# A change to a kernel

A Trainium2 kernel in raw Bass. Each change is traced through the code before it is run; then its result is given, and at the end why.

## The inputs

From the reference program:

~~~python
D_MODEL = 1024
BATCH = 1
SEQ = 128
DEPTH = 2
DEC_BATCH = 1
DEC_SEQ = 512
PAST_LEN = 128
GRID_W = 64
D_SSM = 1024
HEAD_DIM_SSM = 64
N_HEADS_SSM = D_SSM // HEAD_DIM_SSM
N_GROUPS_SSM = 4
D_STATE = 128
D_CONV = 5
SSD_CHUNK = 128
CONV_DIM = D_SSM + 2 * N_GROUPS_SSM * D_STATE
D_GMLP = 1024
N_GROUPS_GMLP = 8
GMLP_GROUP_DIM = D_GMLP // N_GROUPS_GMLP
GMLP_CHUNK = 128
IN_SIZES = (CONV_DIM, D_SSM, 2 * N_HEADS_SSM, D_GMLP, D_GMLP, D_GMLP, D_MODEL, D_MODEL)
D_IN = CONV_DIM + D_SSM + 2 * N_HEADS_SSM + 3 * D_GMLP + 2 * D_MODEL
EPS = 1e-6
kernel_name = 'hybrid_ssd_gmlp_diffusion_step'
_drawn_inputs = setup_inputs
def setup_inputs(seed: int = 0) -> dict:
    key = jax.random.key(seed)
    ks = jax.random.split(key, 24)
    nrm = jax.random.normal
    f32 = jnp.float32
    dt_lo = CONV_DIM + D_SSM
    dt_hi = dt_lo + 2 * N_HEADS_SSM
    w_in = nrm(ks[5], (DEPTH, D_MODEL, D_IN), f32) * D_MODEL ** -0.5
    w_in = w_in.at[:, :, dt_lo:dt_hi].multiply(0.1)
    dt_init = jnp.exp(jax.random.uniform(ks[8], (DEPTH, 2, N_HEADS_SSM), f32,
                                         np.log(1e-3), np.log(1e-1)))
    dt_bias = dt_init + jnp.log(-jnp.expm1(-dt_init))
    return {
        'x_prompt': nrm(ks[0], (BATCH, SEQ, D_MODEL), f32),
        'x_sample': nrm(ks[1], (DEC_BATCH, DEC_SEQ, D_MODEL), f32),
        'state_ssm': 0.5 * nrm(ks[2], (DEC_BATCH, DEPTH, 2, N_HEADS_SSM, HEAD_DIM_SSM, D_STATE), f32),
        'c': nrm(ks[3], (DEC_BATCH, D_MODEL), f32),
        'c_ctx': nrm(ks[4], (D_MODEL,), f32),
        'w_ada': nrm(ks[6], (DEPTH, D_MODEL, 3 * D_MODEL), f32) * 0.5 * D_MODEL ** -0.5,
        'b_ada': 0.01 * nrm(ks[7], (DEPTH, 3 * D_MODEL), f32),
        'norm_w': 1.0 + 0.1 * nrm(ks[9], (DEPTH, D_MODEL), f32),
        'w_in': w_in,
        'conv_w': nrm(ks[10], (DEPTH, D_CONV, CONV_DIM), f32) * D_CONV ** -0.5,
        'conv_b': 0.01 * nrm(ks[11], (DEPTH, CONV_DIM), f32),
        'dt_bias': dt_bias,
        'a_log': jnp.log(jax.random.uniform(ks[12], (DEPTH, 2, N_HEADS_SSM), f32, 1.0, 16.0)),
        'd_skip': 1.0 + 0.1 * nrm(ks[13], (DEPTH, N_HEADS_SSM), f32),
        'ssm_norm_w': 1.0 + 0.1 * nrm(ks[14], (DEPTH, D_SSM), f32),
        'w_out_m': nrm(ks[15], (DEPTH, D_SSM, D_MODEL), f32) * D_SSM ** -0.5,
        'sgu_ln_w': 1.0 + 0.1 * nrm(ks[16], (DEPTH, D_GMLP), f32),
        'sgu_ln_b': 0.1 * nrm(ks[17], (DEPTH, D_GMLP), f32),
        'w_sp': nrm(ks[18], (DEPTH, N_GROUPS_GMLP, GMLP_CHUNK, GMLP_CHUNK), f32) * GMLP_CHUNK ** -0.5,
        'b_sp': 1.0 + 0.1 * nrm(ks[19], (DEPTH, N_GROUPS_GMLP, GMLP_CHUNK), f32),
        'w_out_g': nrm(ks[20], (DEPTH, D_GMLP, D_MODEL), f32) * D_GMLP ** -0.5,
        'w_out': nrm(ks[21], (DEPTH, D_MODEL, D_MODEL), f32) * D_MODEL ** -0.5,
        'final_norm_w': 1.0 + 0.1 * nrm(ks[22], (D_MODEL,), f32),
    }
def setup_inputs(seed=0):
    import zlib
    import numpy as np
    out = dict(_drawn_inputs(seed))
    spreads = {}
    factors = {'conv_b': 2.886,
     'd_skip': 12.576,
     'sgu_ln_w': 5.518,
     'sgu_ln_b': 4.897,
     'b_sp': 5.325,
     'ssm_norm_w': 2.768}
    for name, (base, spread) in spreads.items():
        noise = np.random.default_rng([zlib.crc32(name.encode()), seed]).standard_normal(out[name].shape)
        drawn = base * np.exp(spread * noise) if base else spread * noise
        out[name] = __import__('jax').numpy.asarray(drawn.astype(out[name].dtype))
    for name, factor in factors.items():
        out[name] = (out[name] * factor).astype(out[name].dtype)
    return out
~~~

## The kernel

This version passes the check below. Parts that the changes do not touch are left out, as marked.

~~~python
from contextlib import ExitStack
import concourse.bass as bass
from concourse import mybir
P = 128
DEPTH, DM = 2, 1024
KC = DM // P
CTX, LAT = 128, 512
TOK = CTX + LAT
HALF = TOK // 2
GW, GH = 64, LAT // 64
NCH = TOK // P
NH, HD, NG = 16, 64, 4
# ... lines 13 to 20 left out
NCONV = 16
EPS = 1e-6
NT = NCONV + 8 + 16 + 8 + 32 + 8
N_TILES = 1 + NT
# ... lines 25 to 28 left out
T_UZ, T_G, T_ZM, T_M, T_OUT = 24, 40, 56, 64, 80
GLM_AT = (T_M, T_M + 1) + tuple(T_M + 2 * j for j in range(2, 8))
OM_AT = (T_M + 2, T_M + 3) + tuple(T_M + 2 * j + 1 for j in range(2, 8))
RAWT = NRAW = 3
DTG = 4
WQ = 4
KS = [k + KC // 2 * half for k in range(KC // 2) for half in (0, 1)]
def accumulator_uses():
# ... lines 37 to 40 left out
    for L in range(DEPTH):
        for p in range(NT):
            t = L * NT + p
# ... lines 44 to 54 left out
def weight_at(p):
# ... lines 56 to 59 left out
    if p >= T_OUT or p < T_G:
        return 1 + p
    if p >= T_M:
        return 51 + 4 * GLM_AT.index(p) if p in GLM_AT else 52 + 4 * OM_AT.index(p)
    if p >= T_ZM:
        return 41 + p - T_ZM
    return 49 + 4 * ((p - T_G) // 2) + (p - T_G) % 2
# ... lines 67 to 73 left out
NU = len(A_UNITS)
A_AT = [(18 + a, 2) for a in range(7)] + [(25 + a // 3, 2 + 3 * (a % 3)) for a in range(14)]
X_AT = [(p + 2, 4) for p in CONV_AT[8:14]] + [(24, 3), (24, 6)]
V_BANK = (1, 1, 3, 1)
PBB_AT = (26, 8)
SP_AT = [(29, 4), (30, 4), (31, 4), (33, 4), (35, 4), (37, 4), (38, 6), (39, 6)]
B_AT = [divmod(8 * T_G + 6 * b, 8) for b in range(NU + 2)]
B_AT = [(T_G - 2, 4), (T_G - 1, 8)] + [(p, k + 1) for p, k in B_AT[2:]]
STANDS = sorted([(at, "a", n) for n, at in enumerate(A_AT)] + [(at, "x", n) for n, at in enumerate(X_AT)]
                + [(PBB_AT, "pbb", 0)]
                + [(at, "sp", n) for n, at in enumerate(SP_AT)] + [(at, "b", n) for n, at in enumerate(B_AT)])
def stands(p):
    return [(at[1], what, n) for at, what, n in STANDS if at[0] == p]
JOBS_FIRST = [(0, q, h) for h in (0, 1) for q in (1, 0)]
NF = len(JOBS_FIRST)
JOBS_LATER = [(0, 2, 0), (0, 2, 1)] + [(1, q, h) for q in (1, 0, 2) for h in (0, 1)]
ADA_AT = [[T_ZM + 3, T_ZM + 5, T_ZM + 7] + [T_M + n for n in range(17)] + [T_OUT + n + 1 for n in range(4)],
          [T_M + n + 1 for n in range(8)]]
ADA_BASE = (0, 24)
JOB_AT = [{T_M + 2: 1, T_M + 6: 2, T_M + 10: 3, T_M + 14: 4, T_OUT + 1: 5, T_OUT + 5: 6}, {T_M + 6: 7, T_M + 10: 8}]
SUMS_AT = {T_OUT: 5, T_OUT + 4: 6}
def ada_step(L, p):
    return ADA_BASE[L] + ADA_AT[L].index(p + 1) if p + 1 in ADA_AT[L] else None
# ... lines 97 to 102 stand in the diff
    out = [(8 * (T_UZ + n + 1) + 1, "uz", n) for n in range(1, 16, 2)]
    out += [(8 * (T_G + 2 * j + 2) + 1, "og", j) for j in range(8)]
    out += [(8 * p + k, "a", n) for n, (p, k) in enumerate(A_AT) if 9 <= n < NU]
    out += [(8 * 25 + 3 + 3 * c, "bn", c) for c in range(NCH)] + [(8 * 26 + 7.5, "var", 0), (8 * 27 + 5, "rv", 0),
                                                                             (8 * 27 + 1.5, "pbb", 0)]
    out += [(8 * 27 + 6 + 3 * c, "ln", c) for c in range(NCH)] + [(8 * (30 + i) + 1.5, "scan", i) for i in range(6)]
    for j, (p, k) in enumerate(SP_AT):
        out += [(8 * p + k + 4, "sp", j), (8 * p + k + 7, "yglo", j)]
    out += [(8 * p + k, "b", n) for n, (p, k) in enumerate(B_AT)]
    return [(what, n) for at, what, n in sorted(out)]
class Chain:
    def __init__(self, eng, sem):
        self.eng, self.sem, self.n = eng, sem, 0
    def mark(self, ins):
        ins.then_inc(self.sem, 1)
        self.n += 1
        return self.n
    def wait(self, n=None):
        self.eng.wait_ge(self.sem, self.n if n is None else n)
    def link(self, ins):
        self.mark(ins)
        self.wait()
def build(nc, xT, wts, wada, cT, bada, normw, finalw, ssmw, convw, dtb, alog, dskip, lnw, lnb,
# ... lines 126 to 148 left out
    w_st = new("w_st", [P, 2, KC * P])
    w_hi = new("w_hi", [P, 2, KC * P], F32R)
    w_lo = new("w_lo", [P, 2, KC * P], F32R)
# ... lines 152 to 224 left out
    ssmw_sb = new("ssmw_sb", [P, DEPTH, KC])
    convw_sb = new("convw_sb", [P, DEPTH, NCONV, TAPS + 1])
    dtb_sb = new("dtb_sb", [P, DEPTH])
    ea = new("ea", [32, DEPTH])
    ea_diag = new("ea_diag", [32, DEPTH, 32])
    ea_bc = new("ea_bc", [P, DEPTH, 32])
    dskip_sb = new("dskip_sb", [P, DEPTH, NH])
    lnw_sb = new("lnw_sb", [P, DEPTH, KC])
    bst = new("bst", [P, NCH, 12])
    mv = new("mv", [P, NCH, 2])
    rv = new("rv", [P, NCH, 1])
    rst = new("rst", [P, 2, NCH])
    eps_sb = new("eps_sb", [P, 1])
    warm = new("warm", [P, 1])
    lnb_sb = new("lnb_sb", [P, KC])
    bsh = new("bsh", [P, RAWT + 1, 2])
    sel = new("sel", [P, 32])
    acc = [ctx.enter_context(nc.psum_tensor(f"acc{i}", [P, 2, 512], F32)) for i in range(2)]
    X = [ctx.enter_context(nc.psum_tensor(f"X{i}", [P, 512], F32)) for i in range(4)]
# ... lines 244 to 250 stand in the diff
    x_stored, out_done, wsp_in = sem("x_stored"), sem("out_done"), sem("wsp_in")
    st_in, st_stored = sem("st_in"), sem("st_stored")
    ada_in = [sem("ada_in0"), sem("ada_in1")]
    ada_used, ada_mm = sem("ada_used"), sem("ada_mm")
    pre_in = [sem(f"pre_in{i}") for i in range(2 * NF)]
    row_mm, row_out, job_read = sem("row_mm"), sem("row_out"), sem("job_read")
    c_in, ct_ready, sc_ready = sem("c_in"), sem("ct_ready"), sem("sc_ready")
    sq_ready, sq_used, ssq_ready, stat_ready = sem("sq_ready"), sem("sq_used"), sem("ssq_ready"), sem("stat_ready")
    root_ready, rstd_ready, rbc_ready = sem("root_ready"), sem("rstd_ready"), sem("rbc_ready")
    hpre_ready, hhi_ready, h_ready = sem("hpre_ready"), sem("hhi_ready"), sem("h_ready")
    dte_arg, dte_ready = sem("dte_arg"), sem("dte_ready")
    dtu_ready, dtl_ready = sem("dtu_ready"), sem("dtl_ready")
    ea_ready, diag_ready, ea_mm = sem("ea_ready"), sem("diag_ready"), sem("ea_mm")
    tmT_ready, tm_ready, cum_mm = sem("tmT_ready"), sem("tm_ready"), sem("cum_mm")
    cum_stored, cum_in = sem("cum_stored"), [sem("cum_in0"), sem("cum_in1")]
    cumT_mm, cum_ready, ex_arg, ex_ready = sem("cumT_mm"), sem("cum_ready"), sem("ex_arg"), sem("ex_ready")
    pads_ready, cv_ready, cvt_ready, conv_done = sem("pads_ready"), sem("cv_ready"), sem("cvt_ready"), sem("conv_done")
    tp_ready, tp_out, ln_ready = sem("tp_ready"), sem("tp_out"), sem("ln_ready")
    bt_mm, bt_ready, xw_ready, s_mm, s_out = sem("bt_mm"), sem("bt_ready"), sem("xw_ready"), sem("s_mm"), sem("s_out")
# ... lines 270 to 285 left out
    exr_ready, ex_stored, ex_in = sem("exr_ready"), sem("ex_stored"), [sem("ex_in0"), sem("ex_in1")]
    xf_stored, xf_in = [sem("xf_stored0"), sem("xf_stored1")], [sem("xf_in0"), sem("xf_in1")]
    fin_ready, mga_in, fw_ready = sem("fin_ready"), sem("mga_in"), sem("fw_ready")
    mga_out = [sem("mga_out0"), sem("mga_out1")]
    s_act, s_dve, s_pool = sem("s_act"), sem("s_dve"), sem("s_pool")
    def ada_first(n):
        return ada_pre[:, n, :, :] if n < 4 * NF - 1 else ada_st[:, 0, :, :]
    def job_rows(n):
        return acc[n][:, 0, :] if n < 2 else X[2][:, :]
    def acc_of(t):
        return acc[ACC_USES[t][0]]
    def f(ap):
        return ap.bitcast(F32)
    def chunk_off(c):
        return 0 if c == 0 else LAT0 + P * (c - 1)
    def xcols(pair, c):
        return pair[1][:, 0:P] if c == 0 else pair[0][:, P * (c - 1):P * c]
    def sq_base(n):
        return 7 * n - max(n - 1, 0) // 2
    def evacuated(eng, t):
# ... lines 306 to 311 stand in the diff
        part, (k0, k1) = [(part, ks) for part in range(len(LAST)) for ks in LAST_KS[part]][n]
        rows = slice(P * LAST[part][0], P * LAST[part][1])
        eng.dma_start(yT[:, k0:k1, rows], xr[:, k0:k1, rows]).then_inc(out_done, 16)
    block = ctx.enter_context(nc.Block())
    @block.sync
    def _(sp):
        def weight(t, slot):
            L, p = divmod(t, NT)
            at = L * (N_TILES) + weight_at(p)
            dst, src = w_st[:, slot, :], wts[at, :, :]
            if p in V_AT:
                n, half = KC * P // 2, V_AT.index(p) % 2
                dst = dst.rearrange("p (t n) -> p t n", t=2)
                src = wts[at - half:at - half + 2, :, n * half:n * (half + 1)].rearrange("t p n -> p t n")
            sp.dma_start(dst, src).then_inc(w_landed[slot], 16)
        def ada(n):
            if n >= 2:
                sp.wait_ge(ada_used, n - 1)
            L, q, hf = JOBS_LATER[n // 4]
            sp.dma_start(ada_st[:, n % 2, :, :], wada[L, q, hf, n % 4, :, :, :]).then_inc(ada_in[n % 2], 16)
# ... lines 332 to 334 left out
        def load_consts():
            for dst, src in ((convw_sb, convw), (dtb_sb, dtb), (finalw_sb, finalw), (ssmw_sb, ssmw),
                             (dskip_sb, dskip), (lnw_sb, lnw)):
                dst = dst[0:32] if dst is dtb_sb else dst[:]
                sp.dma_start(dst, src).then_inc(consts_in, 16)
# ... lines 340 to 353 left out
        for t in range(2, DEPTH * NT):
            L, p = divmod(t, NT)
            sp.wait_ge(w_split, WQ * (t - 1))
            weight(t, t % 2)
            j = (p - T_G - 5) // 2
            if 0 <= j < KC and p == T_G + 2 * j + 5:
                evacuated(sp, L * NT + T_G + 2 * j + 1)
                sp.dma_start(mga_dram[:, j, :], c_buf[(1, 4)[j % 2]][:, :]).then_inc(mga_out[j % 2], 16)
            if p == T_ZM + 1:
                sp.wait_ge(tile_done, L * NT + T_ZM)
# ... lines 364 to 367 left out
            if p == T_ZM + 5:
                sp.wait_ge(tile_done, L * NT + T_ZM)
# ... lines 370 to 372 left out
            if L < DEPTH - 1 and p == T_OUT + 3:
                evacuated(sp, L * NT + OM_AT[KC - 1])
                dt_weight(L + 1)
            for i in range(len(ADA_AT[L])):
                if p == (ADA_AT[L][i - 2] + 3 if i >= 2 else T_ZM + 3):
                    if i == 0:
                        sp.wait_ge(y_out, NU * (L + 1))
                    ada(ADA_BASE[L] + i)
        for n in (0, 1, 2, 3, 4, 6, 8):
            sp.wait_ge(fin_ready, n + 1)
            store_y(sp, n)
        sp.wait_ge(out_done, 16 * sum(len(ks) for ks in LAST_KS))
        sp.wait_ge(st_stored, 32 * NG * DEPTH)
        sp.wait_ge(x_stored, 16)
    @block.gpsimd
    def _(pool):
        own = Chain(pool, s_pool)
        nc.gpsimd.memset(tri[:, :, :], 1.0)
        nc.gpsimd.memset(maskb[:, :], 1.0)
        nc.gpsimd.memset(ident[:, :], 0.0)
        nc.gpsimd.memset(ones[:, :], 1.0)
        own.link(nc.gpsimd.memset(eps_sb[:, :], EPS))
        for d in range(2):
            nc.gpsimd.affine_select(out=tri[:, d, :], in_=tri[:, d, :], compare_op=ALU.is_ge, fill=0.0,
                                    base=-d, pattern=[[1, P]], channel_multiplier=-1)
        nc.gpsimd.affine_select(out=maskb[:, :], in_=maskb[:, :], compare_op=ALU.is_ge, fill=0.0,
# ... lines 399 to 411 stand in the diff
            pool.wait_ge(s_pool, n)
            nc.gpsimd.tensor_tensor(quarter(w_lo, slot, q), quarter(w_st, slot, q), f(quarter(w_hi, slot, q)),
# ... lines 414 to 420 stand in the diff
                    split_hi(slot, q + 1)
# ... lines 422 to 433 stand in the diff
        def acc_ready(t):
            at, n = ACC_USES[t]
            if n > 0:
                pe.wait_ge(acc_free[at], n)
        def v_tile(t, half, ready=None, hooks=()):
            j = V_AT.index(t % NT) // 2
            if half == 0:
                acc_ready(t)
                if j > 0:
                    pe.wait_ge(v_made, KC // 2 * (t // NT) + j)
                if j == 3:
                    pe.wait_ge(tp_out, 8 * (t // NT) + 6)
                if ready is not None:
                    pe.wait_ge(hpre_ready, 8 * (ready[2] + 1))
            a, s = acc_of(t), t % 2
            for i in range(KC // 2):
                k = KC // 2 * half + i
                pe.wait_ge(w_split, WQ * t + i + 1)
                if ready is not None:
                    for r in ready[0:2]:
                        pe.wait_ge(r, 8 * ready[2] + k + 1)
                for c in range(NCH):
                    out = X[V_BANK[j]][:, 2 * P:4 * P] if c == NCH - 1 else \
                        a[:, c // 2, 2 * P * (c % 2):2 * P * (c % 2 + 1)]
                    for n, (w, x) in enumerate(((w_hi, h_hi), (w_lo, h_hi), (w_hi, h_lo))):
# ... lines 459 to 462 left out
                    if i == KC // 2 - 1 and c == NCH - 1:
                        last.then_inc(tile_done, 1)
# ... lines 465 to 467 left out
        def tile(t, hi, lo, ready=None, hooks=(), more=0, ks=KS):
            acc_ready(t)
            for n, k in enumerate(ks):
                last = chunk(t, k, hi, lo, ready, more)
                if n == KC - 1:
                    last.then_inc(tile_done, 1)
# ... lines 474 to 476 left out
        def split_in(t, k):
            pe.wait_ge(w_split, WQ * t + k % WQ + 1)
        def chunk(t, k, hi, lo, ready=None, more=0):
            a, s, cols = acc_of(t), t % 2, slice(k * P, (k + 1) * P)
            split_in(t, k)
            for n, (w, x) in enumerate(((w_hi, hi), (w_lo, hi), (w_hi, lo))):
                if ready is not None and n != 1:
# ... lines 484 to 506 left out
        def opening(hi, lo):
# ... lines 508 to 520 left out
            last.then_inc(tile_done, 1)
# ... lines 522 to 571 left out
        def last_tile(t, hi, lo):
            acc_ready(t)
            a, s = acc_of(t), t % 2
            for part, (c0, c1) in enumerate(LAST):
                rows = slice(P * c0, P * c1)
                for at, k in enumerate(KS):
# ... lines 578 to 580 left out
                    for n, (w, x) in enumerate(((w_hi, hi), (w_lo, hi), (w_hi, lo))):
# ... lines 582 to 589 left out
                last.then_inc((last_half, tile_done)[part], 1)
# ... lines 591 to 610 left out
        def transposes(src, n):
            if n > 1:
                pe.wait_ge(tp_out, n - 1)
            for c in range(NCH):
                last = nc.tensor.transpose(xcols((X[0], X[1]), c), src(c), ident[:, :])
# ... lines 616 to 663 left out
        def b_burst(L, b):
            base = NU * L
            if b >= 4:
                pe.wait_ge(y_out, base + b - 3)
            if b >= 3 and b % 2 == 1:
                pe.wait_ge(m_ready, base + b - 1)
# ... lines 670 to 692 left out
            if b < NU:
# ... lines 694 to 697 left out
                else:
                    pe.wait_ge(gm_ready, base + b)
# ... lines 700 to 734 left out
        for L in range(DEPTH):
            T0 = L * NT
# ... lines 737 to 742 left out
            def stand(what, n):
                return lambda: {"a": lambda: a_burst(L, n), "x": lambda: x_transposes(n),
                                "pbb": lambda: pbb_products(L),
                                "sp": lambda: spatial(L, n), "b": lambda: b_burst(L, n)}[what]()
            def within(p):
                return [(k, stand(what, n)) for k, what, n in stands(p)]
            if L == 0:
                opening(*h)
            else:
                pe.wait_ge(sh_ready, 2 * L)
                tile(T0, p_hi, p_lo, ready=(phi_ready, plo_ready, L - 1), more=2,
# ... lines 754 to 757 left out
            for p in range(1, T_G):
# ... lines 759 to 763 left out
                if p in V_AT:
                    v_tile(T0 + p, V_AT.index(p) % 2, hooks=hooks,
                           ready=(hhi_ready, h_ready, L) if L > 0 and p < RAWT + 2 else None)
                else:
                    tile(T0 + p, *rows, hooks=hooks, more=more)
                if p == (2, 6)[L]:
                    dt_cums2(L)
            for j in range(8):
                p = T_G + 2 * j
                tile(T0 + p, *h, hooks=within(p))
                tile(T0 + p + 1, yg_hi, yg_lo, ready=(yghi_ready, yg_ready, L) if j == 0 else None,
                     hooks=within(p + 1))
            for j in range(8):
                tile(T0 + T_ZM + j, *h, hooks=within(T_ZM + j))
            for p in range(T_M, T_OUT):
                if p in GLM_AT:
                    tile(T0 + p, *h, hooks=[(5, lambda: stat_mm(2 * L + 1))] if p == GLM_AT[1] else [])
                else:
                    tile(T0 + p, ym_hi, ym_lo, ready=(ymhi_ready, ym_ready, L) if p == OM_AT[0] else None,
                         hooks=[(3, lambda: stat_bc(2 * L + 1))] if p == OM_AT[0] else [])
                if p in JOB_AT[L]:
                    job_mm(JOB_AT[L][p])
            for j in range(8):
                if L == DEPTH - 1 and j == 7:
                    last_tile(T0 + T_OUT + j, mh_hi, mh_lo)
                    continue
                tile(T0 + T_OUT + j, mh_hi, mh_lo, ready=(mhi_ready, mh_ready, L) if j == 0 else None,
                     ks=range(KC) if j == 0 else KS,
                     hooks=[(6, lambda: stat_part(2 * L + 2))] if j == 7 else
                     [(4, lambda: job_mm(JOB_AT[L][T_OUT + 5]))] if j == 6 and L == 0 else [])
                if T_OUT + j in JOB_AT[L] and j != 5:
                    job_mm(JOB_AT[L][T_OUT + j])
    @block.scalar
    def _(act):
        own = Chain(act, s_act)
# ... lines 799 to 804 stand in the diff
                lat = dst_lat.rearrange("p (r w) -> p r w", w=GW)
            else:
                lat = dst_lat.rearrange("p (w r) -> p r w", r=GH)
            return [(dst_ctx, a[:, 0, 0:CTX]),
                    (lat[:, 0:n0, :], a[:, 0, CTX:HALF].rearrange("p (r w) -> p r w", w=GW)),
                    (lat[:, n0:GH, :], a[:, 1, 0:HALF].rearrange("p (r w) -> p r w", w=GW))]
        def root(n):
            if n % 2 == 1 or n == 0:
                act.wait_ge(stat_ready, n + 1)
                A(rst[:, 0, :], X[0][:, 0:NCH], ACT.Sqrt, scale=1.0 / DM, bias=eps_sb[:, 0:1]).then_inc(root_ready, 1)
            else:
                act.wait_ge(sum_ready, n // 2)
                A(rst[:, 0, :], rst[:, 0, :], ACT.Sqrt, scale=1.0 / DM, bias=eps_sb[:, 0:1]).then_inc(root_ready, 1)
        def part_copy(n):
            act.wait_ge(part_ready, n // 2)
            A(rst[:, 0, :], X[0][:, 0:NCH], ACT.Copy).then_inc(part_out, 1)
        def rs_copy(n):
            act.wait_ge(rbc_ready, n + 1)
            A(c_buf[4][:, CTX:TOK], X[0][:, :], ACT.Copy)
            A(c_buf[4][:, 0:CTX], X[1][:, 0:P], ACT.Copy).then_inc(rs_ready, 1)
        def warm_root():
            own.link(A(warm[:, :], eps_sb[:, :], ACT.Sqrt))
        def square(n, k, src):
            if k >= 2:
                act.wait_ge(sq_used, sq_base(n) + k - 1)
            elif n > 0:
                act.wait_ge(stat_ready, n)
            A(c_buf[2 + k % 2][:, :], src, ACT.Square).then_inc(sq_ready, 1)
        def final_weight(k, rows):
            A(xr[:, k, rows], xr[:, k, rows], ACT.Copy, scale=finalw_sb[:, k:k + 1]).then_inc(fw_ready, 1)
        def tp_copy(dst, n):
            act.wait_ge(tp_ready, n)
            A(dst[:, 1:NCH, :], X[0][:, :].rearrange("p (c n) -> p c n", n=P), ACT.Copy)
            A(dst[:, 0, :], X[1][:, 0:P], ACT.Copy).then_inc(tp_out, 1)
        act.wait_ge(c_in, 16)
        A(sc[:, 0, :, :], c_sb[:, :, :], ACT.Tanh, scale=0.5).then_inc(ct_ready, 1)
        def row_copy(n):
# ... lines 842 to 844 left out
            A(ada_row[:, n % 2, :], job_rows(n), ACT.Copy).then_inc(row_out, 1)
# ... lines 846 to 854 left out
        for L in range(DEPTH):
            T0 = L * NT
# ... lines 857 to 871 left out
            if L == 0:
# ... lines 873 to 877 left out
                row_copy(2)
                row_copy(3)
                act.wait_ge(job_read, NF)
                for k in range(KC // 2, KC):
                    h_high(k)
                act.wait_ge(consts_in, 16 * 6)
                act.wait_ge(dt_done, 1)
                a = acc_of(("dt", 0))
                own.link(A(bsh[:, RAWT, :], a[:, 1, HALF:HALF + 2], ACT.Identity, bias=dtb_sb[:, 0:1]))
                free(("dt", 0), A(halves(c_buf[0]), a[:, :, 0:HALF], ACT.Copy))
                evacuated(act, ("dt", 0))
                act.sem_inc(dtrow_ready, 1)
            else:
                root(2 * L)
                rs_copy(2 * L)
                h_high(0)
                act.wait_ge(pads_ready, L + 1)
                def raw_conv(p):
                    evacuated(act, T0 + p)
                    for n, (dst, src) in enumerate(pieces(halves(raw_buf(p)), *raw_row(p), L)):
# ... lines 898 to 903 stand in the diff
                last.then_inc(dtrow_ready, 1)
                for k in range(1, KC):
                    h_high(k)
            def a_copies(a):
                if a > 0:
                    c, g = A_UNITS[a - 1]
                    n = NU * L + a
                    act.wait_ge(s_mm, n)
                    cols = slice(g * GC, (g + 1) * GC)
                    if c == 0:
                        if g > 0 or L > 0:
                            act.wait_ge(st_stored, 32 * (NG * L + g))
                        A(ctx_st[:, :], X[3][:, :], ACT.Copy).then_inc(s_out, 1)
                        act.wait_ge(s_out, n)
                        for d in range(2):
                            act.dma_start(st_out[L, d, :, cols], ctx_st[:, d * GC:(d + 1) * GC])\
                                .then_inc(st_stored, 16)
                    else:
                        if c < NCH - 1:
                            last = A(states[2 * c][:, cols], X[3][:, 0:GC], ACT.Copy)
                        if c > 1:
                            last = A(states[2 * (c - 2) + 1][:, cols], X[3][:, GC:2 * GC], ACT.Copy)
                        last.then_inc(s_out, 1)
                if a < NU:
# ... lines 928 to 931 left out
                    A(bt[:, a % 2, :], X[2][:, 0:P], ACT.Copy).then_inc(bt_ready, 1)
# ... lines 933 to 940 left out
                act.wait_ge(cv_ready, n + 1)
                if n > 0:
                    act.wait_ge(conv_done, n)
                A(cvt[:, 0:CW], cv[:, i % 2, 0:CW], ACT.Tanh).then_inc(cvt_ready, 1)
            def copies(p):
                for k, what, n in stands(p):
                    if what == "x":
                        x_copy(n)
                    elif what == "a":
                        a_copies(n)
            for p in range(T_UZ):
                t = T0 + p
                if L == 0 or p >= RAWT:
                    act.wait_ge(tile_done, t + 1)
                if p in V_AT:
                    j, half = divmod(V_AT.index(p), 2)
                    if half == 1:
                        g = slice(2 * j, 2 * j + 2)
                        free(t, A(v_tok[:, g, 0:NCH - 1, :].rearrange("p g c n -> p c g n"),
                                  acc_of(t)[:, :, :].rearrange("p b (c g n) -> p (b c) g n", c=2, n=P),
# ... lines 961 to 966 stand in the diff
                    continue
                i = CONV_AT.index(p)
# ... lines 969 to 974 stand in the diff
                    continue
                if i >= 2:
                    act.wait_ge(cv_ready, NCONV * L + i - 1)
                else:
                    act.wait_ge(pads_ready, L + 1)
# ... lines 980 to 985 stand in the diff
                        act.dma_start(cum_dram[L, NH * d:NH * (d + 1), :], cum_t[32 * d:32 * d + NH, :])\
                            .then_inc(cum_stored, 16)
                    act.wait_ge(ex_arg, L + 1)
                    A(ex[:, :, :, :], ex[:, :, :, :], ACT.Exp).then_inc(ex_ready, 1)
                    for rows in (slice(0, NH), slice(64, 64 + NH)):
                        A(c_buf[4][rows, :], cum_t[rows, :], ACT.Exp).then_inc(exr_ready, 1)
                    act.wait_ge(exr_ready, 2 * (L + 1))
                    for d in range(2):
                        act.dma_start(ex_dram[L, :, d, :, :], c_buf[4][64 * d:64 * d + NH, :]).then_inc(ex_stored, 16)
                if i == 9:
                    act.dma_start(lnb_sb[:, :], lnb[L:L + 1, :].rearrange("l (k p) -> p (l k)", p=P),
                                  allow_slow_non_contiguous=True).then_inc(wsp_in, 16)
                    act.dma_start(states[0][:, :], h0[L, 0, :, :]).then_inc(st_in, 16)
                    act.dma_start(states[2 * (NCH - 2) + 1][:, :], h0[L, 1, :, :]).then_inc(st_in, 16)
                if L == 0 and i == 1:
                    dt_exp()
                    dt_log()
                copies(p + 1)
                conv_tanh(i)
            act.dma_start(wsp_sb[:, :, :], wsp[L, :, :, :]).then_inc(wsp_in, 16)
# ... lines 1006 to 1015 left out
                c, g = B_UNITS[u]
                rows = ex_dram[L, g, :, :, P * c:P * (c + 1)].rearrange("d (i e) t -> e (d i) t", e=2)
                for e in range(2):
                    act.dma_start(ex_bc[u % 2][HD * e:HD * (e + 1), :, :].rearrange("p d (i t) -> p (d i) t", t=P),
                                  rows[e].partition_broadcast(HD)).then_inc(ex_in[u % 2], 16)
            for what, n in order_act():
                if what == "a":
                    a_copies(n)
                elif what == "root":
                    act.wait_ge(vvar, L + 1)
                    A(rv[:, :, :], mv[:, :, 1:2], ACT.Sqrt, bias=eps_sb[:, 0:1]).then_inc(vroot, 1)
                elif what == "yghi":
                    act.wait_ge(ya_ready, 8 * L + n + 1)
                    A(yg_hi[:, n, :], c_buf[4][:, :], ACT.Copy).then_inc(yghi_ready, 1)
                elif what == "uz":
                    t = T0 + T_UZ + n
                    act.wait_ge(tile_done, t + 1)
                    if n % 2 == 0:
                        free(t, A(halves(uz[:, n // 2, :]), acc_of(t)[:, :, 0:HALF], ACT.Gelu_apprx_tanh))
                    else:
# ... lines 1036 to 1041 stand in the diff
                        act.wait_ge(scan_done, L + 1)
                        load_cum(0)
                        load_cum(1)
                elif what == "glg":
                    t = T0 + T_G + 2 * n
# ... lines 1047 to 1052 stand in the diff
                        d = dmat[:, (n - 1) % 2, :, :]
                        A(d, d, ACT.Exp).then_inc(e_ready, 1)
                        if n + 1 < NU:
                            load_cum(n + 1)
                    if n < NU:
                        c, g = B_UNITS[n]
                        act.wait_ge(cum_in[n % 2], 32 * (NU // 2 * L + n // 2 + 1))
                        if n >= 2:
                            act.wait_ge(m_ready, NU * L + n - 1)
                        for h in range(HPG):
                            j = HPG * g + h
                            last = A(dmat[:, n % 2, h, :], cum_bc[n % 2][:, 0, h, :], ACT.Identity,
                                     bias=ncf[:, c, j:j + 1])
                            last = A(cum_bc[n % 2][:, 1, h, :], cum_bc[n % 2][:, 1, h, :], ACT.Identity,
                                     bias=ebs[:, c, j:j + 1])
                        last.then_inc(t_ready, 1)
                        act.wait_ge(gm_ready, NU * L + n + 1)
                        if n < 2:
                            act.wait_ge(sp_used, 8 * L + 4 * (n + 1))
                        for h in range(HPG):
                            j = NH + HPG * g + h
                            last = A(gdt[:, n % 2, h, :], gm[:, n % 2, 1, :], ACT.Copy, scale=tm[:, c, j:j + 1])
                        last.then_inc(gb_ready, 1)
                    if HPG <= n - 1 < NU:
                        act.wait_ge(y_out, NU * L + n - 2)
                        load_ex(n - 1)
            for j in range(8):
                t = T0 + T_ZM + j
# ... lines 1081 to 1086 stand in the diff
            act.dma_start(xr[:, :, :], xT if L == 0 else x_mid).then_inc(x_in, 16)
            def merge_hi(k):
                act.wait_ge(mg_ready, 8 * L + k + 1)
                A(mh_hi[:, k, :], mg[:, k, :], ACT.Copy).then_inc(mhi_ready, 1)
            for j in range(8):
                t = T0 + GLM_AT[j]
                act.wait_ge(tile_done, t + 1)
                if j == 0:
                    evacuated(act, t - 1)
                elif j == 1:
                    act.wait_ge(ym_ready, 8 * (L + 1))
# ... lines 1098 to 1103 stand in the diff
                if j == 1:
# ... lines 1105 to 1111 stand in the diff
                if L == DEPTH - 1 and j == 7:
                    for part, (c0, c1) in enumerate(LAST):
                        rows = slice(P * c0, P * c1)
                        act.wait_ge(last_out, part + 1)
                        if part == 0:
                            act.wait_ge(sq_used, sq_base(2 * DEPTH) + KC - 2)
                        A(c_buf[3][:, rows], xr[:, j, rows], ACT.Square).then_inc(sq_ready, 1)
                        if part == 0:
                            part_copy(2 * DEPTH)
                        act.wait_ge(sq_ready, 8 * 2 * DEPTH + KC + part)
                        final_weight(j, rows)
                        act.wait_ge(sum_ready, DEPTH + part)
                        A(rst[:, 0, c0:c1], rst[:, 0, c0:c1], ACT.Sqrt, scale=1.0 / DM, bias=eps_sb[:, 0:1])\
                            .then_inc(root_ready, 1)
                    for n in (5, 7, 9):
                        act.wait_ge(fin_ready, n + 1)
# ... lines 1128 to 1133 stand in the diff
                if L == DEPTH - 1:
                    act.wait_ge(sq_ready, 8 * 2 * DEPTH + j + 1)
                    final_weight(j, slice(0, TOK))
                if L < DEPTH - 1:
                    act.wait_ge(amul_ready, L + 3)
                    for v, cols in ((0, slice(0, CTX)), (1, slice(CTX, TOK))):
                        last = A(p_hi[:, j, cols], xr[:, j, cols], ACT.Copy, scale=amul[:, L + 1, v, j:j + 1])
                    last.then_inc(phi_ready, 1)
                    if j == 6:
                        act.wait_ge(job_read, 10)
                        A(p_hi[:, :, TOK:TOK + 2], mods[:, 3 * (L + 1), :, :].rearrange("p v k -> p k v"), ACT.Copy)\
                            .then_inc(sh_ready, 1)
            if L < DEPTH - 1:
                act.dma_start(x_mid, xr[:, :, :]).then_inc(x_stored, 16)
    @block.vector
    def _(dve):
        own = Chain(dve, s_dve)
        TT, STT, TS = nc.vector.tensor_tensor, nc.vector.scalar_tensor_tensor, nc.vector.tensor_scalar
        def free(t, ins):
            ins.then_inc(acc_free[ACC_USES[t][0]], 1)
        def per_head(ap, w):
            return ap.unsqueeze(2).broadcast_to([P, ap.shape[1], w])
        def ada(n):
            job, part = n // 4, n % 4
            src = ada_st[:, n % 2, :, :]
# ... lines 1159 to 1163 left out
            for kk in range(2):
                k = 2 * part + kk
                for v in range(2):
                    o, w, s = ada_acc[job % 2][:, v, :], src[:, kk, :], sc[:, 1, k, v:v + 1]
# ... lines 1168 to 1199 left out
        def add_square(n, k):
            dve.wait_ge(sq_ready, 8 * n + k + 1)
            src = c_buf[2 + k % 2][:, :]
            ins = nc.vector.tensor_copy(ssq[:, :], src) if k == 0 else TT(ssq[:, :], ssq[:, :], src, ALU.add)
# ... lines 1204 to 1231 left out
        for L in range(DEPTH):
            T0 = L * NT
# ... lines 1234 to 1237 left out
            def h_low(k):
                dve.wait_ge(hhi_ready, 8 * L + k + 1)
                for v, cols, r in SEG:
                    last = STT(out=h_lo[:, k, cols], in0=h_pre[:, k, cols], scalar=mods[:, 3 * L, v, k:k + 1],
                               in1=f(h_hi[:, k, cols]), op0=ALU.add, op1=ALU.subtract)
# ... lines 1243 to 1248 left out
            def unscaled(p):
                t = ("dt", L) if p == "dt" else T0 + p
                if p == "dt":
                    dve.wait_ge(dt_done, L + 1)
                else:
                    dve.wait_ge(tile_done, t + 1)
# ... lines 1255 to 1316 left out
            def dt_plus():
# ... lines 1318 to 1320 left out
                STT(out=e, in0=u, scalar=1.0, in1=e, op0=ALU.subtract, op1=ALU.subtract)
            def dt_finish():
# ... lines 1323 to 1325 left out
                own.link(TT(lu, lu, e, ALU.subtract))
# ... lines 1327 to 1362 left out
            for i in range(NCONV):
# ... lines 1364 to 1366 left out
                else:
                    evacuated(dve, T0 + CONV_AT[i])
# ... lines 1369 to 1493 left out
            for what, n in order_dve():
                if what == "a":
                    a_unit(n)
                elif what == "bn":
# ... lines 1498 to 1502 left out
                elif what == "var":
# ... lines 1504 to 1507 left out
                elif what == "pbb":
# ... lines 1509 to 1514 left out
                elif what == "rv":
                    dve.wait_ge(vroot, L + 1)
                    own.link(nc.vector.reciprocal(rv[:, :, :], rv[:, :, :]))
                elif what == "ln":
                    TS(v_tok[:, :, n, :], v_tok[:, :, n, :], mv[:, n, 0:1], rv[:, n, 0:1], ALU.subtract, ALU.mult)\
                        .then_inc(ln_ready, 1)
                elif what == "scan":
                    scan(n)
                elif what == "uz":
                    t, j = T0 + T_UZ + n, n // 2
# ... lines 1525 to 1530 left out
                elif what == "sp":
                    sgu(n)
                elif what == "yglo":
                    dve.wait_ge(yghi_ready, 8 * L + n + 1)
                    TT(yg_lo[:, n, :], c_buf[4][:, :], f(yg_hi[:, n, :]), ALU.subtract).then_inc(yg_ready, 1)
                elif what == "og":
                    t = T0 + T_G + 2 * n + 1
                    evacuated(dve, t - 1)
                    dve.wait_ge(tile_done, t + 1)
# ... lines 1540 to 1547 left out
            def later(p):
                n = ada_step(L, p)
                if n is not None:
# ... lines 1551 to 1563 left out
            for j in range(8):
                t = T0 + T_ZM + j
# ... lines 1566 to 1590 left out
                STT(out=ym_lo[:, j, :], in0=c_buf[1][:, :], scalar=ssmw_sb[:, L, j:j + 1], in1=f(ym_hi[:, j, :]),
                    op0=ALU.mult, op1=ALU.subtract).then_inc(ym_ready, 1)
                later(T_ZM + j)
            def merge_lo(k):
                dve.wait_ge(mhi_ready, 8 * L + k + 1)
                TT(mh_lo[:, k, :], mg[:, k, :], f(mh_hi[:, k, :]), ALU.subtract).then_inc(mh_ready, 1)
            rstd(2 * L + 1)
            for j in range(8):
                p = T_M + 2 * j
                t = T0 + OM_AT[j]
                later(p)
                evacuated(dve, T0 + GLM_AT[j])
# ... lines 1603 to 1605 left out
                dve.wait_ge(tile_done, t + 1)
# ... lines 1607 to 1621 left out
            for j in range(8):
                if L == DEPTH - 1 and j == 7:
                    continue
                t = T0 + T_OUT + j
                dve.wait_ge(tile_done, t + 1)
                n0 = HALF
                for v, cols, src in ((0, slice(0, CTX), acc_of(t)[:, 0, 0:CTX]),
                                     (1, slice(CTX, n0), acc_of(t)[:, 0, CTX:HALF]),
                                     (1, slice(n0, TOK), acc_of(t)[:, 1, 0:HALF])):
                    last = STT(out=xr[:, j, cols], in0=src, scalar=mods[:, 3 * L + 2, v, j:j + 1],
                               in1=xr[:, j, cols], op0=ALU.mult, op1=ALU.add)
                free(t, last)
                if T_OUT + j - 1 in JOB_AT[L]:
                    job_out(NF - 1 + JOB_AT[L][T_OUT + j - 1])
                if L == 0 and T_OUT + j in SUMS_AT:
                    column_sums(SUMS_AT[T_OUT + j])
                later(T_OUT + j)
                if j < 7:
                    add_square(2 * L + 2, j)
                if L < DEPTH - 1:
                    dve.wait_ge(phi_ready, 8 * L + j + 1)
                    for v, cols in ((0, slice(0, CTX)), (1, slice(CTX, TOK))):
                        last = STT(out=p_lo[:, j, cols], in0=xr[:, j, cols], scalar=amul[:, L + 1, v, j:j + 1],
                                   in1=f(p_hi[:, j, cols]), op0=ALU.mult, op1=ALU.subtract)
                    last.then_inc(plo_ready, 1)
                    if j == 6:
                        dve.wait_ge(sh_ready, 2 * L + 1)
                        TT(p_lo[:, :, TOK:TOK + 2], mods[:, 3 * (L + 1), :, :].rearrange("p v k -> p k v"),
                           f(p_hi[:, :, TOK:TOK + 2]), ALU.subtract).then_inc(sh_ready, 1)
                        dt_scaled(L + 1, 0, KC)
        t, gate = DEPTH * NT - 1, mods[:, 3 * DEPTH - 1, :, KC - 1:KC]
# ... lines 1653 to 1677 left out
        dve.wait_ge(tile_done, t + 1)
# ... lines 1679 to 1738 left out
~~~

## The check

Each version is built for the chip and then run in the instruction-level simulator with its race detector on. The run must end, and the outputs must be finite and agree with the reference within bounds. A version can fail by a data race, a semaphore race, a deadlock, NaN or inf, wrong values, a read of memory that it has not written, or a refusal by the build. The simulator fills memory that was never written with NaN and refuses most reads of bytes that still belong to an earlier tile.

## Change 1, to the kernel above

~~~diff
--- before.py
+++ after.py
@@ -97,6 +97,7 @@
 def order_act():
     out = [(8 * (T_UZ + n + 1), "uz", n) for n in range(16)] + [(8 * (T_G + 2 * j + 1), "glg", j) for j in range(8)]
     out += [(8 * p + k + 0.5, what, n) for (p, k), what, n in STANDS if p > T_UZ and what in ("a", "b")]
+    out += [(8 * (p - 1) + 0.2, "w", p) for p in range(T_G + 3, T_ZM + 2, 2)]
     out += [(8 * 27 + 4, "root", 0)] + [(8 * p + k + 5, "yghi", j) for j, (p, k) in enumerate(SP_AT)]
     return [(what, n) for at, what, n in sorted(out)]
 def order_dve():
@@ -244,7 +245,7 @@
     def sem(name):
         return ctx.enter_context(nc.semaphore(name))
     w_landed = [sem("w_landed0"), sem("w_landed1")]
-    w_split, tile_done, w_go = sem("w_split"), sem("tile_done"), sem("w_go")
+    w_split, tile_done, whi_ready = sem("w_split"), sem("tile_done"), sem("whi_ready")
     acc_free = [sem("acc_free0"), sem("acc_free1")]
     consts_in, consts_made, x_in = sem("consts_in"), sem("consts_made"), sem("x_in")
     norm_in, x_half = sem("norm_in"), sem("x_half")
@@ -306,6 +307,8 @@
         eng.wait_ge(acc_free[ACC_USES[t][0]], ACC_USES[t][1] + 1)
     def raw_buf(p):
         return c_buf[2 if p in ("dt", 2) else 3]
+    def quarter(w, slot, q):
+        return w[:, slot, :].rearrange("p (b q n) -> p q b n", b=2, n=P)[:, q, :, :]
     def halves(buf):
         return buf[:, 0:TOK].rearrange("p (b n) -> p b n", b=2)
     def store_y(eng, n):
@@ -399,13 +402,8 @@
                                 base=0, pattern=[[-1, P]], channel_multiplier=1)
         nc.gpsimd.affine_select(out=ident[:, :], in_=ident[:, :], compare_op=ALU.not_equal, fill=1.0,
                                 base=0, pattern=[[-1, P]], channel_multiplier=1).then_inc(consts_made, 1)
-        def quarter(w, slot, q):
-            return w[:, slot, :].rearrange("p (b q n) -> p q b n", b=2, n=P)[:, q, :, :]
-        def split(slot, landed, done):
-            pool.wait_ge(w_landed[slot], landed)
-            if done is not None:
-                pool.wait_ge(tile_done, done)
-                pool.sem_inc(w_go, 1)
+        def split(slot):
+            pool.wait_ge(w_landed[slot], 16)
         def split_hi(slot, q):
             nc.gpsimd.tensor_copy(quarter(w_hi, slot, q), quarter(w_st, slot, q)).then_inc(s_pool, 1)
         def split_lo(slot, q, n):
@@ -414,7 +412,7 @@
                                     ALU.subtract).then_inc(w_split, 1)
         base = own.n
         for slot in range(2):
-            split(slot, 16, None)
+            split(slot)
             split_hi(slot, 0)
             for q in range(WQ):
                 if q + 1 < WQ:
@@ -422,12 +420,11 @@
                 split_lo(slot, q, base + WQ * slot + q + 1)
         with pool.Fori(1, DEPTH * NT // 2) as i:
             for slot in range(2):
-                split(slot, 16 * i + 16, 2 * i + slot - 1)
-                split_hi(slot, 0)
                 for q in range(WQ):
-                    if q + 1 < WQ:
-                        split_hi(slot, q + 1)
-                    split_lo(slot, q, 2 * WQ * i + (base + WQ * slot + q + 1))
+                    if q % 2 == 0:
+                        pool.wait_ge(whi_ready, 4 * i + (2 * slot + q // 2 + 1 - 4))
+                    nc.gpsimd.tensor_tensor(quarter(w_lo, slot, q), quarter(w_st, slot, q), f(quarter(w_hi, slot, q)),
+                                            ALU.subtract).then_inc(w_split, 1)
     @block.tensor
     def _(pe):
         mm = nc.tensor.matmul
@@ -799,6 +796,15 @@
         A = nc.scalar.activation
         def free(t, ins):
             ins.then_inc(acc_free[ACC_USES[t][0]], 1)
+        def weight_hi(t):
+            if t >= DEPTH * NT:
+                return
+            s = t % 2
+            act.wait_ge(w_landed[s], 16 * (t // 2 + 1))
+            act.wait_ge(tile_done, t - 1)
+            for q in (0, 2):
+                out, src = (w[:, s, :].rearrange("p (b q n) -> p q b n", b=2, n=P)[:, q:q + 2, :, :] for w in (w_hi, w_st))
+                A(out, src, ACT.Copy).then_inc(whi_ready, 1)
         def pieces(a, dst_ctx, dst_lat, L):
             n0 = (HALF - CTX) // GW
             if L % 2 == 0:
@@ -898,6 +904,7 @@
                         last = A(dst, src, ACT.Identity, bias=bsh[:, p, min(n, 1):min(n, 1) + 1])
                     last.then_inc(raw_ready, 1)
                 raw_conv(0)
+                weight_hi(T0 + 2)
                 evacuated(act, ("dt", L))
                 for n, (dst, src) in enumerate(pieces(halves(raw_buf("dt")), *dt_row, L)):
                     last = A(dst, src, ACT.Identity, bias=bsh[:, RAWT, min(n, 1):min(n, 1) + 1])
@@ -961,6 +968,7 @@
                                   ACT.Gelu_apprx_tanh))
                         A(v_tok[:, g, NCH - 1, :], X[V_BANK[j]][:, 2 * P:4 * P].rearrange("p (g n) -> p g n", n=P),
                           ACT.Gelu_apprx_tanh).then_inc(v_made, 1)
+                    weight_hi(t + 2)
                     if L > 0 and p == RAWT + 1:
                         conv_tanh(NRAW - 1)
                     copies(p + 1)
@@ -969,6 +977,7 @@
                 if L > 0 and i < NRAW:
                     if i > 0:
                         raw_conv(p)
+                        weight_hi(t + 2)
                         conv_tanh(i - 1)
                         (dt_exp, dt_log)[i - 1]()
                         copies(p + 1)
@@ -980,6 +989,7 @@
                 for dst, src in pieces(acc_of(t), *raw_row(i), L):
                     last = A(dst, src, ACT.Copy)
                 free(t, last)
+                weight_hi(t + 2)
                 if i == (4, 5)[L]:
                     act.wait_ge(cum_ready, L + 1)
                     for d in range(2):
@@ -1036,6 +1046,7 @@
                         if n > 1:
                             evacuated(act, t - 2)
                         A(halves(c_buf[0]), acc_of(t)[:, :, 0:HALF], ACT.Tanh, scale=0.5).then_inc(zt_ready, 1)
+                    weight_hi(t + 2)
                     if n == 12:
                         act.wait_ge(cum_stored, 32 * (L + 1))
                         act.wait_ge(ex_stored, 32 * (L + 1))
@@ -1047,6 +1058,9 @@
                     act.wait_ge(tile_done, t + 1)
                     evacuated(act, t - 1)
                     free(t, A(halves(c_buf[0]), acc_of(t)[:, :, 0:HALF], ACT.Tanh, scale=0.5))
+                    weight_hi(t + 2)
+                elif what == "w":
+                    weight_hi(T0 + n)
                 else:
                     if 1 <= n <= NU:
                         act.wait_ge(d_ready, NU * L + n)
@@ -1081,6 +1095,7 @@
                 act.wait_ge(tile_done, t + 1)
                 evacuated(act, t - 1)
                 A(halves(c_buf[0]), acc_of(t)[:, :, 0:HALF], ACT.Tanh, scale=0.5).then_inc(zt_ready, 1)
+                weight_hi(t + 2)
                 act.wait_ge(y2_ready, 8 * L + j + 1)
                 square(2 * L + 1, j, c_buf[1][:, :])
                 A(ym_hi[:, j, :], c_buf[1][:, :], ACT.Copy, scale=ssmw_sb[:, L, j:j + 1]).then_inc(ymhi_ready, 1)
@@ -1098,6 +1113,7 @@
                 else:
                     evacuated(act, T0 + OM_AT[j - 2])
                 free(t, A(halves(c_buf[j % 2]), acc_of(t)[:, :, 0:HALF], ACT.Tanh, scale=0.5))
+                weight_hi(t + 2)
                 if j == 0:
                     root(2 * L + 1)
                     continue
@@ -1105,7 +1121,12 @@
                     act.wait_ge(rbc_ready, 2 * L + 2)
                     A(c_buf[2][:, CTX:TOK], X[0][:, :], ACT.Copy, scale=0.5)
                     A(c_buf[2][:, 0:CTX], X[1][:, 0:P], ACT.Copy, scale=0.5).then_inc(ry_ready, 1)
+                if j == 1:
+                    weight_hi(T0 + T_M + 4)
+                if j > 1:
+                    weight_hi(T0 + OM_AT[j - 1] + 2)
                 merge_hi(j - 1)
+            weight_hi(T0 + OM_AT[KC - 1] + 2)
             merge_hi(KC - 1)
             warm_root()
             for j in range(8):
@@ -1128,6 +1149,7 @@
                         store_y(act, n)
                     continue
                 evacuated(act, T0 + T_OUT + j)
+                weight_hi(T0 + T_OUT + j + 2)
                 if j == 7:
                     part_copy(2 * L + 2)
                 square(2 * L + 2, j, xr[:, j, :])
~~~

### Trace

1. Hunks in order.
- `order_act` gains items `"w"`, p = 43, 45, …, 57.
- Semaphore `w_go` is replaced by `whi_ready`.
- `quarter` moves out to `build` level.
- The pool's `split` keeps only the wait `w_landed[slot] >= 16`, for slots 0 and 1 of the prologue.
- The pool's `Fori` loses its `w_landed` and `tile_done` waits and its `split_hi` calls. It waits on `whi_ready` before quarters 0 and 2, then does only the subtraction into `w_lo`.
- ScalarE gains `weight_hi(t)`: it waits for `w_landed` and `tile_done`, then does two copies `w_st` to `w_hi`, each incrementing `whi_ready`.
- Calls of `weight_hi` are added in the raw-conv, V, conv, `uz`, `glg`, `"w"`, T_ZM, T_M and T_OUT parts.

2. Operands of the new copies. `quarter` views 8 chunks of 128 as b=2, q=4, n=128, so the copy covers `[P, 2, 2, 128]` in SBUF, source F32, destination F32R. ScalarE already writes such hi buffers with `ACT.Copy` (`yg_hi`, whose F32 view is taken with `f`). The same slices are used for source and destination. Both are SBUF, which ScalarE reads and writes. The shapes are sound, and `f` is defined at `build` level, so the pool's subtraction keeps its names. Whether an omitted line still names `w_go` cannot be seen.

3. Count on `whi_ready`. Each tile gives two increments, beginning with tile 2. Pool: `4 * i + (2 * slot + q // 2 + 1 - 4)` with t = 2i + slot.
- t=2 (i=1, slot 0): waits 1 and 2.
- t=3: 3 and 4.
- t=175 (i=87, slot 1): 4·87+2+1−4 = 347, then 348 = 2·174.
- In general tile t's first wait is 2(t−2)+1.
So the count names tile t only if ScalarE calls `weight_hi` for 2, 3, 4, … in exactly that order. The pool now has no other wait that ties it to tile t. This order must be checked place by place.

4. Ordering that `weight_hi` supplies, if the order holds. `act.wait_ge(w_landed[s], 16 * (t // 2 + 1))` covers the arrival of tile t in its slot. `tile_done >= t - 1` means tiles 0 to t−2 are finished, so PE no longer reads `w_hi` or `w_lo` of that slot. The pool's `w_lo` write inherits both through `whi_ready`. Sync issues `weight(t, t % 2)` after `w_split >= WQ * (t - 1)`, which means all quarters of t−2 have been subtracted, and each subtraction follows the ScalarE copy. This protocol is sound under the order of step 3.

5. Layer 0 up to T_ZM.
- p = 0 to 23 take the V branch or the conv branch, each with `weight_hi(t + 2)`: tiles 2 to 25.
- `uz` n = 0 to 15: tiles 26 to 41.
- `glg` j is keyed 8·(41+2j) and prepares 42+2j. `"w"` p is keyed 8·(p−1)+0.2: 43 at 336.2, between glg 0 at 328 and glg 1 at 344. The last pair is glg 7 at 440 (tile 56) and w 57 at 448.2. The order is 42, 43, …, 57.
- T_ZM j = 0 to 7: tiles 58 to 65.
This stretch is monotone and each tile appears once.

6. Could the new waits block ScalarE here? In the `t + 2` calls the `tile_done` wait equals the one already passed (`t + 1`). For w 43, `tile_done >= 42` needs tile 41, whose `yg_hi` items have keys at most 8·39+11 = 323, earlier than 336.2. Sync's `evacuated(sp, L * NT + T_G + 2 * j + 1)` at p = T_G+2j+5 delays weight T_G+2j+6, which ScalarE wants at glg j+2, after it has itself passed `evacuated(act, t - 1)` for T_G+2j+3. No cycle shows in the printed lines.

7. T_M. The two tables with T_M = 64:
- GLM_AT = 64, 65, 68, 70, 72, 74, 76, 78.
- OM_AT = 66, 67, 69, 71, 73, 75, 77, 79.
Trips:
- j=0: `weight_hi(t + 2)` = 66, then `continue`.
- j=1: 67, then `weight_hi(T0 + T_M + 4)` = 68.
- j=2: t = 68, so `weight_hi(t + 2)` = 70; afterwards `weight_hi(T0 + OM_AT[j - 1] + 2)` = OM_AT[1]+2 = 69.
- j=3: 72, then OM_AT[2]+2 = 71.
- j=7: 80, then 79. After the loop: 81.
Every tile is prepared, but the order is 68, 70, 69, 72, 71, …. Is there something that makes ScalarE stop at 70 until 69 is split?

8. ScalarE at `weight_hi(70)`. `tile_done >= 69` was already waited at the head of j=2 (`t + 1` = 69). `w_landed[0] >= 16 * 36` needs weight 70, issued after `w_split >= 4·69`, meaning tile 68 is split. Tile 68 has been computed, so this holds. Sync issued weight 69 before weight 70 and does not wait for 69's subtraction. So nothing stops it: there is no deadlock here, and the copies run into slot 0.

9. The pool at that moment. After tile 68, `whi_ready` = 2·67 = 134. The pool stands at tile 69 (i=34, slot 1) and waits for 4·34+2+1−4 = 135, then 136. Tile 70's two copies supply exactly 135 and 136. The pool then executes `tensor_tensor(quarter(w_lo, 1, q), quarter(w_st, 1, q), f(quarter(w_hi, 1, q)))` for all four quarters. At that point `w_hi` slot 1 still holds tile 67, and ScalarE next executes `weight_hi(69)`, writing those same bytes. No wait orders that write against the pool's reads. The pool also reads `w_st` slot 1 with no wait on the DMA of weight 69: only `weight_hi(69)` waits `w_landed[1]` for it, and this comes later. The page on DMA says only the full semaphore count shows that data has landed.

10. Consequences. `w_split` then releases `chunk(69, …)` on PE, which reads `w_hi` slot 1 while ScalarE may be writing it. The values of `w_lo` for 69 would also be built from tile 67's high part. In turn the pool meets tile 70 at 137, given by 69's copies. The same happens for the pairs 71/72 to 79/80.

11. Remaining places. T_OUT j gives 82 to 89, so tiles 88 and 89 of layer 1 are prepared at the end of layer 0. Layer 1 goes on with `weight_hi(T0 + 2)` = 90, then p=1 gives 91, and so on in order up to T_M. The guard `t >= DEPTH * NT` drops calls past 175; the printed part of the last T_OUT tile needs none.

12. Weighing. The swap at j=2 occurs on every schedule, since ScalarE issues 70 before 69 and the pool's threshold is a plain count. The increments all come from one in-order engine, so the semaphore itself is not racing; what is unordered is memory: the pool's (and PE's) reads of `w_hi` slot 1 against ScalarE's write. Wrong values would follow, but the race detector should speak first. The forecast is a data race in layer 0 at tile 69.

Verdict before the run: it fails with a data race (chance of passing: 4 in 100).

### Result

The version failed with a data race.

~~~text
RaceCondition: Single-core race (core 0)
READ(w_hi_53) without proper synchronization with prior op WRITE(w_hi_53) which is Activation instruction #742, but this READ is only synchronized with Activation instructions through #740.
Prior Instruction I-13485 : ACT Activation wait:S[tile_done]>=68 out=[dt.float32r@w_hi_53_set+1024:[[2048, 128], [128, 2], [512, 2], [1, 128]]] in=[dt.float32@w_st_52_set+1024:[[2048, 128], [128, 2], [512, 2], [1, 128]], 0, 1, 0] func=ActivationFunctionType.Copy  update:S[whi_ready]++1
Current Instruction I-722 :  PL TensorTensor wait:S[whi_ready]>=R[Pool_tmp_719] out=[dt.float32r@w_lo_54_set+1024:[[2048, 128], [512, 2], [1, 128]]] in=[dt.float32@w_st_52_set+1024:[[2048, 128], [512, 2], [1, 128]], dt.float32@w_hi_53_set+1024:[[2048, 128], [512, 2], [1, 128]]] op=AluOpType.subtract  update:S[w_split]++1
~~~

## Trying a fix

Step 9 found it. I-13485, waiting `tile_done` 68, is `weight_hi(69)` writing `w_hi` slot 1 (offset 1024); I-722 is the pool's tile-69 subtraction, released by tile 70's counts. Tiles 69 to 80 need ascending preparation, odd before even in each trip from j=2.

~~~diff
--- before.py
+++ after.py
@@ -1114,4 +1114,6 @@
                     evacuated(act, T0 + OM_AT[j - 2])
                 free(t, A(halves(c_buf[j % 2]), acc_of(t)[:, :, 0:HALF], ACT.Tanh, scale=0.5))
+                if j > 1:
+                    weight_hi(T0 + OM_AT[j - 1] + 2)
                 weight_hi(t + 2)
                 if j == 0:
@@ -1124,6 +1126,4 @@
                 if j == 1:
                     weight_hi(T0 + T_M + 4)
-                if j > 1:
-                    weight_hi(T0 + OM_AT[j - 1] + 2)
                 merge_hi(j - 1)
             weight_hi(T0 + OM_AT[KC - 1] + 2)
~~~

The T_M order becomes 66, 67, 68, 69, 70, up to 80, then 81, so each `whi_ready` count names its own tile. The moved call waits for `tile_done` of at most what the trip's head already passed, and the needed weight DMA precedes tile 70's. Counts stay equal. The remaining risk is a fault in T_OUT or layer 1, which the first run did not reach; their printed order is ascending. Chance of passing: 86 in 100.

The patched version passed the check.

The pass confirms the order: each `whi_ready` count now follows its own tile's copies, so the patch cures the fault, and T_OUT and layer 1 held too (the patched version was not run on a chip). It gives up only the chance to prepare an even tile ahead of the odd one; the high split stays on ScalarE. The read of `w_st` without a wait, which step 9 named, was not reported. Another place to mend would be one `whi_ready` per slot, since the tiles of each slot are prepared in ascending order even without the patch (read from the code, not run).

## Why change 1 failed

A count stands for a tile only while the producer's calls within that count include that tile's; `4 * i + (2 * slot + q // 2 + 1 - 4)` assumes ascending tiles. Before the change the pool itself waited through `split(...)` for the weight's arrival and for `tile_done`, and made the high part with `split_hi`.

A run on a chip could give wrong values: its engines synchronize only through semaphores, so tile 69's low part could be formed from tile 67's high part (not run).

The trace in hindsight. Steps 7 to 9 decided the case and hold when recounted: the issue order in T_M, the count after tile 68, and the lack of any wait that stops ScalarE at tile 70. The result confirms the race on `w_hi` slot 1; the read of `w_st` without a wait that step 9 also named was not reported, and the run does not show that it races. Step 9's words that `w_hi` slot 1 "still holds tile 67" when the pool subtracts, and step 10's inference from them, do not hold on every schedule: the message names the write of tile 69's high part as the prior operation, so the unordered read can also come after it. Step 2 left open a hidden use of `w_go`, and step 6 closed its deadlock doubt on printed lines only; the patched version's pass supports both.

To carry over. When a consumer's wait is a plain count that must stand for one tile, list the producer's calls in issue order through every loop and confirm that the calls within each count include that tile's.
